# A change to a kernel

A Trainium2 kernel in Tile. Each change is traced through the code before it is run; then its result is given, and at the end why.

## The inputs

From the reference program:

~~~python
D_MODEL = 1024
BATCH = 1
SEQ = 256
DEPTH = 2
N_MIXERS = 4
D_FF = 2816
MEM_LEN = 256
X_HEADS = 4
X_HEAD_DIM = 128
X_WIDTH = X_HEADS * X_HEAD_DIM
POOL_WINDOWS = (2, 4, 8, 16)
POOL_GROUPS = len(POOL_WINDOWS)
POOL_GROUP_DIM = D_MODEL // POOL_GROUPS
DIFF_HEAD_DIM = 64
DIFF_HEADS = D_MODEL // (2 * DIFF_HEAD_DIM)
DIFF_QK = DIFF_HEADS * 2 * DIFF_HEAD_DIM
DIFF_V = DIFF_HEADS * 2 * DIFF_HEAD_DIM
Q_BLOCK = 128
MLSTM_HEADS = 4
MLSTM_HEAD_DIM = D_MODEL // MLSTM_HEADS
MLSTM_CONV = 4
MLSTM_CHUNK = 64
GLA_HEADS = 4
GLA_KEY_DIM = D_MODEL // 2 // GLA_HEADS
GLA_VALUE_DIM = D_MODEL // GLA_HEADS
GLA_GATE_RANK = 16
GLA_TAU = 16.0
GLA_CHUNK = 64
NORM_EPS = 1e-6
SUBLN_EPS = 1e-5
POOL_IN = D_MODEL + X_WIDTH
DIFF_IN = 2 * DIFF_QK + DIFF_V + X_WIDTH
MLSTM_IN = 4 * D_MODEL + 2 * MLSTM_HEADS + X_WIDTH
GLA_IN = 2 * GLA_HEADS * GLA_KEY_DIM + 2 * D_MODEL + GLA_GATE_RANK + X_WIDTH
MIX_OUT = D_MODEL + X_WIDTH
DEPTH_2 = 1
HEAD_DIM = 64
MOBA_HEADS = 8
def setup_inputs(seed=0):
    out = dict(first_inputs(seed))
    for name, value in second_inputs(seed + 1).items():
        if name != "x":
            out[name + "_2"] = value
    return out
def setup_inputs(seed=0):
    import zlib
    import numpy as np
    out = dict(_drawn_inputs(seed))
    spreads = {}
    factors = {'mem_norm_g': 6.435,
     'b_ada_2': 3.271,
     'norm_attn_2': 6.142,
     'norm_ffn_2': 6.134,
     'norm_final_2': 2.776}
    for name, (base, spread) in spreads.items():
        noise = np.random.default_rng([zlib.crc32(name.encode()), seed]).standard_normal(out[name].shape)
        drawn = base * np.exp(spread * noise) if base else spread * noise
        out[name] = __import__('jax').numpy.asarray(drawn.astype(out[name].dtype))
    for name, factor in factors.items():
        out[name] = (out[name] * factor).astype(out[name].dtype)
    return out
~~~

## The kernel

This version passes the check below. Parts that the changes do not touch are left out, as marked.

~~~python
import itertools
import math
from contextlib import ExitStack
import concourse.bass as bass
import concourse.tile as tile
from concourse import mybir
from concourse._compat import with_exitstack
F32 = mybir.dt.float32
F32R = mybir.dt.float32r
BF16 = mybir.dt.bfloat16
I32 = mybir.dt.int32
U32 = mybir.dt.uint32
AF = mybir.ActivationFunctionType
OP = mybir.AluOpType
AX = mybir.AxisListType
PSUM = bass.MemoryType.PSUM
P = 128
D = 1024
S = 256
NT = S // P
# ... lines 21 to 36 left out
def pipeline(units, order):
    for tick in range(len(units) + max(d for _, d in order)):
        for s, d in order:
            if s is None:
                yield
                continue
            n = tick - d
            if 0 <= n < len(units) and s < len(units[n]):
                units[n][s]()
        yield
@with_exitstack
def kernel_body(ctx: ExitStack, tc: tile.TileContext, A, LAY, stop=None):
    nc = tc.nc
    ctx.enter_context(tc.manual_schedule())
    V, ACT, G, PE = nc.vector, nc.scalar, nc.gpsimd, nc.tensor
    def pool(name, bufs=1, **kw):
# ... lines 53 to 58 left out
    def ptr():
        return ps.tile([P, 512], F32, name="tr", tag="tr", bufs=2)
    def psm():
        return ps.tile([P, 512], F32, name="sm", tag="sm", bufs=2)
    def small(shape, name, dt=F32, bufs=4):
        return cst.tile(shape, dt, name=name, tag=name, bufs=bufs)
    def row(ap, n=D, eng=None):
# ... lines 66 to 89 left out
    def add_weight(name, lo=0, hi=None):
        for ap, nk, w in list(chunks(name))[lo:hi]:
            items.append((ap, nk, w, None))
# ... lines 93 to 102 left out
    def split_one():
        j = st["split"]
        load_to(j + cfg["raw"])
        _, nk, w, call = items[j][:4]
# ... lines 107 to 110 left out
        else:
# ... lines 112 to 115 left out
            ACT.activation(hi[:, :n], r[:, :n], AF.Copy)
# ... lines 117 to 132 left out
    def split_more(n):
        for _ in range(n):
            split_one()
    def fetch(n):
        got, k = [], 0
        for _ in range(n):
# ... lines 139 to 148 left out
    def mm3(out, a, b, start, stop):
        PE.matmul(out, a[0], b[0], start=start, stop=False)
        PE.matmul(out, a[0], b[1], start=False, stop=False)
        PE.matmul(out, a[1], b[0], start=False, stop=stop)
    def split_evac(dst, src, scale=None, dve=False):
        hi, lo = dst
        if scale is None:
            if dve:
                V.tensor_copy(hi, src)
            else:
                ACT.activation(hi, src, AF.Copy)
            V.tensor_tensor(lo, src, hi.bitcast(F32), op=OP.subtract)
        else:
            if dve:
                V.tensor_scalar(hi, src, scale, None, op0=OP.mult)
            else:
                ACT.activation(hi, src, AF.Copy, scale=scale)
            V.scalar_tensor_tensor(lo, src, scale, hi.bitcast(F32), op0=OP.mult, op1=OP.subtract)
# ... lines 167 to 169 left out
    def proj_row(act, n, before, w=512):
        got = fetch(n)
        out = []
        for t in range(NT):
# ... lines 174 to 176 left out
            out.append(p)
        run_deferred()
        return out
    def proj_col(act, got, ct, out):
        for c, k, kt in got:
            mm3(out, c[:, k, ct * P:(ct + 1) * P], act[:, kt, :], kt == 0, kt == 7)
# ... lines 183 to 194 left out
    def drain(*gens):
        for g in gens:
            for _ in g:
                pass
    def tr(out, in_):
        PE.transpose(out, in_, ident)
    def rsq(out, ss, n, eps):
        m = small([P, 16], "ms")
        w = ss.shape[1]
        V.tensor_scalar(m[:, :w], ss, 1.0 / n, eps, op0=OP.mult, op1=OP.add)
        G.tensor_tensor(out, m[:, :w], mhalf[:, :w], op=OP.pow)
    def sumsq(src, out, scale=1.0):
        ACT.activation(junk[:, :src.shape[1]], src, AF.Square, scale=scale, accum_out=out)
    class Norm:
        deep = False
        def __init__(self, g, eng=None):
            self.g = row(g, eng=eng)
            self.rstd = small([P, NT], "rstd", bufs=3)
            self.ss = small([P, NT, 2], "ssn", bufs=2)
# ... lines 214 to 222 left out
        def T(self, t, h, dst=None):
            xg = self.xg.pop((t, h))
            p = ptr()
            for k in range(4):
                tr(p[:, k * P:(k + 1) * P], xg[:, k * P:(k + 1) * P])
            split_evac((dst or hT)[:, h * 4:h * 4 + 4, t * P:(t + 1) * P], p.rearrange("p (k t) -> p k t", k=4))
        def stats(self, t):
            s1 = small([P, 1], "ss")
            V.tensor_tensor(s1, self.ss[:, t, 0:1], self.ss[:, t, 1:2], op=OP.add)
# ... lines 232 to 237 left out
    class ModNorm:
        deep = True
        def __init__(self, i, g, hh):
# ... lines 241 to 243 left out
            self.ss = small([P, NT, 4], "ssm", bufs=2)
# ... lines 245 to 257 left out
        def stats(self, t):
            hh, ss = self.t[t], self.ss[:, t].rearrange("p (a b) -> p a b", b=2)
            s2, r, c = small([P, 2], "s2"), small([P, 1], "r2"), small([P, 1], "r3")
            V.scalar_tensor_tensor(s2[:, :1], ss[:, 0, :1], EPS, ss[:, 0, 1:], op0=OP.add, op1=OP.add)
# ... lines 262 to 265 left out
            V.tensor_tensor(s2[:, 1:], ss[:, 1, :1], ss[:, 1, 1:], op=OP.add)
            V.scalar_tensor_tensor(c, s2[:, :1], EPS, s2[:, 1:2], op0=OP.mult, op1=OP.add)
# ... lines 268 to 272 left out
            self.keep.append(keep)
        def scaled(self, t, src, c):
            hh = self.t[t]
            V.tensor_scalar(hh[:, :512], src[:, :512], c, None, op0=OP.mult)
            ACT.activation(hh[:, 512:], src[:, 512:], AF.Copy, scale=c)
        def realT(self, t):
            if self.a is None:
                self.a = small([P, 8], "ma", bufs=2)
                V.scalar_tensor_tensor(self.a, self.sc, 1.0, gains[self.i], op0=OP.add, op1=OP.mult)
            fs = []
            for h in range(2):
                p = ptr()
                for k in range(4):
                    tr(p[:, k * P:(k + 1) * P], self.t[t][:, (4 * h + k) * P:(4 * h + k + 1) * P])
                f = cst.tile([P, 512], F32, name="xg", tag="xg", bufs=2)
                for k in range(4):
                    c, q = slice(4 * h + k, 4 * h + k + 1), slice(k * P, (k + 1) * P)
                    if h:
                        ACT.activation(f[:, q], p[:, q], AF.Identity, bias=self.sh[:, c], scale=self.a[:, c])
                    else:
                        V.tensor_scalar(f[:, q], p[:, q], self.a[:, c], self.sh[:, c], op0=OP.mult, op1=OP.add)
                fs.append(f)
            for h, f in enumerate(fs):
# ... lines 296 to 300 left out
    def out_proj(act, K, groups, update, nxt, first=None):
        todo = [first] if first else []
        for h in range(2):
            p = [pmm() for _ in range(NT)]
            k0 = 0
            for gi, n in enumerate(groups):
# ... lines 307 to 327 left out
    def out_proj_k(segs, update, nxt, tail=2, ahead=None):
        p = [[pmm() for _ in range(2)] for _ in range(NT)]
        n = len(segs)
        def mm(t, h, gis, gots):
            for gi in gis:
                act, k0 = segs[gi]
                for c, k, _ in gots[gi][h]:
# ... lines 335 to 349 left out
        for t in range(NT):
            for h in range(2):
                cut = n - 1 if nxt.deep and t and h else n
                mm(t, h, range(n - tail, cut), gots)
                if cut < n:
                    was = dict(cfg)
                    cfg.update(ahead=0)
                    ahead.append(fetch(4))
# ... lines 358 to 367 left out
                if cut < n:
                    ahead.append(fetch(4))
# ... lines 370 to 373 left out
    def half_add(t, h, p):
        s = xt[t][:, h * 512:(h + 1) * 512]
        V.scalar_tensor_tensor(s, p, 0.5, s, op0=OP.mult, op1=OP.add)
    def plain_add(t, h, p):
        s = xt[t][:, h * 512:(h + 1) * 512]
        V.tensor_tensor(s, p, s, op=OP.add)
    def ada_piece(b, r):
# ... lines 381 to 384 left out
        for k in range(2):
# ... lines 386 to 388 left out
            else:
                V.scalar_tensor_tensor(acc, r[:, k], c, acc, op0=OP.mult, op1=OP.add)
        if k0 == 6:
            deferred.append(lambda: ada_sum(blk, acc))
    def ada_sum(blk, acc):
        kind, h = blk // 2, blk % 2
        p = psm()
        if kind in (2, 5):
            PE.matmul(p[0:1, :], ones[:, 0:1], acc, start=True, stop=True)
            gr = st["fp"].tile([1, 512], F32, name="gr", tag="gr", bufs=1)
            ACT.activation(gr, p[0:1, :], AF.Copy)
            nc.scalar.dma_start(gdram[kind // 3:kind // 3 + 1, h * 512:(h + 1) * 512], gr)
        else:
            for c in range(4):
                PE.matmul(p[:, c:c + 1], acc[:, c * P:(c + 1) * P], ones[:, 0:1], start=True, stop=True)
            j = kind * 8 + h * 4
            V.tensor_tensor(mod[:, j:j + 4], p[:, :4], bada[:, j:j + 4], op=OP.add)
    def bcast_rows(dst, rstd):
        p = psm()
        for t in range(NT):
            tr(p[:, t * P:(t + 1) * P], rstd[:, t:t + 1].to_broadcast([P, P]))
        ACT.activation(dst, p[:, :S], AF.Copy)
        return dst[:, None, :].to_broadcast([P, 2, S])
    def ffn(n, nxt, stk):
# ... lines 413 to 420 left out
        def finish(b, g):
            hi, lo = gT[:, 2 * b:2 * b + 2, :]
            ACT.activation(hi, g, AF.Copy)
            late.append(lambda: V.tensor_tensor(lo, g, hi.bitcast(F32), op=OP.subtract))
        s0, g0 = (fp.tile([P, 2, S], F32, name=x, tag=x, bufs=2) for x in ("silu", "gate"))
        for t, p in enumerate(proj_row(hT, 4, n.before)):
            r = n.rstd[:, t:t + 1]
            ACT.activation(s0[:, t], p[:, :256], AF.Silu, scale=r)
            V.scalar_tensor_tensor(g0[:, t], p[:, 256:], r, s0[:, t], op0=OP.mult, op1=OP.mult)
        rbb = bcast_rows(rb, n.rstd)
        for b in range(1, 11):
            s = fp.tile([P, 2, S], F32, name="silu", tag="silu", bufs=2)
            def evac(c0, m, p):
                if c0 == 0:
# ... lines 435 to 438 left out
                    if b == 1:
                        q = ptr().rearrange("p (k t) -> p k t", k=2)
                        for t in range(NT):
                            for k in range(2):
                                tr(q[:, k, t * P:(t + 1) * P], g0[:, t, k * P:(k + 1) * P])
# ... lines 444 to 448 left out
            drain(proj_cols(hT, 4, 4, evac))
        if callable(nxt):
            nxt = nxt(fp)
        if nxt.deep:
            flush()
            drain(out_proj_k([(gT, 2 * i) for i in range(11)], half_add, nxt, 3, nxt.got))
# ... lines 455 to 458 left out
    def mem_units(sp, qT, rstd, kT, v, dst, tags):
        turn = itertools.cycle(tags)
        def make(hp, t):
            e = {}
            def s0():
                p = psm()
                pv = p.rearrange("p (j m) -> p j m", j=2)
                for j in range(2):
                    PE.matmul(pv[:, j], qT[:, 2 * hp + j, t * P:(t + 1) * P], kT[:, 2 * hp + j, :], start=True, stop=True)
                rs = small([P, 1], "xscale", bufs=4)
                V.tensor_scalar(rs, rstd[:, t:t + 1], XS, None, op0=OP.mult)
                mx, nb, sm, rc = (small([P, 2], x, bufs=6) for x in ("mx", "nb", "sum", "rc"))
                V.tensor_reduce(mx, pv, axis=AX.X, op=OP.max)
                V.tensor_scalar(nb, mx, rs, -1.0, op0=OP.mult, op1=OP.mult)
                ee = sp.tile([P, 2, S], F32, name="e", tag=next(turn), bufs=1)
                for j in range(2):
                    ACT.activation(ee[:, j], pv[:, j], AF.Exp, bias=nb[:, j:j + 1], scale=rs, accum_out=sm[:, j:j + 1])
                e["e"], e["s"], e["r"] = ee, sm, rc
            def s1():
                V.reciprocal(e["r"], e["s"])
                for j in range(2):
                    V.tensor_scalar(e["e"][:, j], e["e"][:, j], e["r"][:, j:j + 1], None, op0=OP.mult)
            def s2():
                p = ptr()
                for j in range(2):
                    for m in range(2):
                        i = 2 * j + m
                        tr(p[:, i * P:(i + 1) * P], e["e"][:, j, m * P:(m + 1) * P])
                e["p"] = sp.tile([P, 4, P], F32, name="pt", tag="pt", bufs=2)
                V.tensor_copy(e["p"], p.rearrange("p (i t) -> p i t", i=4))
            def s3():
                p = ptr()
                for j in range(2):
                    for m in range(2):
                        PE.matmul(p[:, j * P:(j + 1) * P], v[:, m, (2 * hp + j) * P:(2 * hp + j + 1) * P], e["p"][:, 2 * j + m, :],
                                  start=m == 0, stop=m == 1)
                split_evac(dst[:, 2 * hp:2 * hp + 2, t * P:(t + 1) * P], p[:, :2 * P].rearrange("p (j t) -> p j t", j=2), dve=True)
            return [s0, s1, s2, s3]
        return [make(hp, t) for hp in range(2) for t in range(NT)]
    def step(*gens):
        for g in gens:
            next(g, None)
# ... lines 501 to 508 left out
    KT, VV = {}, {}
# ... lines 510 to 517 left out
    ada = list(enumerate(chunks("w_ada")))
# ... lines 519 to 538 left out
    for n in range(NE):
        while us < NE and us < AHEAD + -(-(NE - AHEAD) * (n + 1) // last):
            seq.append("u")
            us += 1
        seq.append("v")
    cnt = {"u": 0, "v": 0}
    for x_ in seq:
        n = cnt[x_]
        cnt[x_] += 1
        items.append((A["peer_u"][n], 8, P, None) if x_ == "u" else (A["peer_v"][n], 1, D, None))
# ... lines 549 to 556 left out
    V.tensor_scalar(ident, ident, 0.0, None, op0=OP.is_equal)
# ... lines 558 to 565 left out
    mrstd = small([P, NT], "mrstd", bufs=1)
    mss = small([P, NT, 2], "mss", bufs=1)
    fs = {}
    def mem_T(t, h):
        p = ptr().rearrange("p (k t) -> p k t", k=4)
        for k in range(4):
            tr(p[:, k], mt[t][:, (4 * h + k) * P:(4 * h + k + 1) * P])
        fs[t, h] = mp.tile([P, 4, P], F32, name="xg", tag="xg", bufs=4)
        V.tensor_tensor(fs[t, h], p, cols[:, 81 + 4 * h:85 + 4 * h, None].to_broadcast([P, 4, P]), op=OP.mult)
        hi, lo = mT[:, 4 * h:4 * h + 4, t * P:(t + 1) * P]
        ACT.activation(hi, fs[t, h], AF.Copy)
# ... lines 577 to 579 left out
    for h in range(2):
        lo.pop(0)()
        lo.append(mem_T(1, h))
# ... lines 583 to 585 left out
    p = [pmm() for _ in range(NT)]
    kt = 0
    for i in range(4):
        c, nk, _ = nextw()
# ... lines 590 to 595 left out
    s2 = small([P, NT], "s2")
    V.tensor_tensor(s2, mss[:, :, 0], mss[:, :, 1], op=OP.add)
# ... lines 598 to 602 left out
    for l in range(2):
        for t, p in enumerate(proj_row(mT, 4, lambda t: None) if l else p):
            ACT.activation(VV[l][:, t, :], p, AF.Copy, scale=mrstd[:, t:t + 1])
# ... lines 606 to 611 left out
        for i, _ in enumerate(proj_cols(mT, 4, 4, lambda c0, m, p, l=l: V.tensor_tensor(KT[l][:, c0:c0 + m, :], p, rbb, op=OP.mult))):
            if l == 0:
                n0.T(i // 2, i % 2)
    sng = small([P, 1], "sng", bufs=1)
    V.tensor_scalar(sng, cols[:, 80:81], 1.0 - LAM_INIT, None, op0=OP.mult)
    ll = small([P, 2], "ll", bufs=1)
    lx = lp.rearrange("p (a b) d -> p a b d", b=2)
    V.tensor_tensor(lx[:, :, 0], lx[:, :, 0], lx[:, :, 1], op=OP.mult)
    V.tensor_reduce(ll, lx[:, :, 0], axis=AX.X, op=OP.add)
    ACT.activation(ll, ll, AF.Exp)
    nlam = small([P, 1], "nlam", bufs=1)
    V.scalar_tensor_tensor(nlam, ll[:, 1:2], -LAM_INIT, ll[:, 0:1], op0=OP.add, op1=OP.subtract)
# ... lines 624 to 627 left out
    for b, lo in enumerate(BUCKET_STARTS):
        hi = BUCKET_STARTS[b + 1] if b + 1 < len(BUCKET_STARTS) else S
        G.tensor_copy(rr[:, S - hi:S - lo], tab[:, b:b + 1].to_broadcast([16, hi - lo]))
# ... lines 631 to 640 left out
    with pool("pl") as sp:
        cat = Split(sp.tile([P, 12, S], F32R, name="cat_hi"), sp.tile([P, 12, S], F32R, name="cat_lo"))
        pb = sp.tile([P, 4, 384], F32, name="poolB")
        G.dma_start(pb, A["pool_band"])
        psc = cols[:, 72:80]
        u = [sp.tile([P, D], F32, name=f"u{t}") for t in range(NT)]
        qT = sp.tile([P, 4, S], F32, name="xq")
        units = mem_units(sp, qT, n1.rstd, KT[0], VV[0], Split(cat.hi[:, 8:, :], cat.lo[:, 8:, :]), ("ea", "eb", "ec"))
        def u_part(h):
            got = fetch(4)
            for t in range(NT):
# ... lines 652 to 656 left out
                ACT.activation(u[t][:, h * 512:(h + 1) * 512], p, AF.Copy, scale=n1.rstd[:, t:t + 1])
# ... lines 658 to 660 left out
        def pooled(c0):
            p = pmm()
            for j in range(2):
                ct = c0 + j
                o = p[:, j * S:(j + 1) * S]
                PE.matmul(o, u[0][:, ct * P:(ct + 1) * P], pb[:, c0 // 2, :S], start=True, stop=False, skip_group_check=True)
                PE.matmul(o[:, P:], u[1][:, ct * P:(ct + 1) * P], pb[:, c0 // 2, S:], start=False, stop=True, skip_group_check=True)
            split_evac(hT[:, c0:c0 + 2, :], p.rearrange("p (j t) -> p j t", j=2))
        def mixed():
# ... lines 670 to 673 left out
            for ct in range(8):
                g, db = ct // 2, ct % 2
                p = psm()[:, :S]
# ... lines 677 to 679 left out
                split_evac(cat[:, ct, :], p, psc[:, ct:ct + 1])
                if ct % 2:
                    yield
        drain(u_part(0), proj_cols(hT, 4, 4, lambda c0, m, p: ACT.activation(qT[:, c0:c0 + m, :], p, AF.Copy)))
        o = out_proj_k([(cat, k) for k in range(0, 12, 2)], plain_add, n2)
        fill = itertools.chain(u_part(1), mixed(), o)
        counts = [0, 1, 1, 0, 1, 1, 1, 2] + [1] * 6
        for n, _ in zip(counts, pipeline(units, [(1, 2), (3, 3), (None, 0), (0, 0), (2, 2)])):
            for _ in range(n):
                step(fill)
        drain(fill)
# ... lines 691 to 702 left out
    with pool("df") as sp:
        cat = Split(sp.tile([P, 12, S], F32R, name="cat_hi"), sp.tile([P, 12, S], F32R, name="cat_lo"))
        nd = sp.tile([P, S], F32, name="nd")
        G.dma_start(nd, A["neg_dist"])
        v = sp.tile([P, NT, D], F32, name="v")
        qx = sp.tile([P, 4, S], F32, name="xq")
        q = [sp.tile([P, 4, S], F32, name="q", tag=f"q{b}", bufs=1) for b in range(2)]
        k = [sp.tile([P, 4, S], F32, name="k", tag=f"k{b}", bufs=1) for b in range(2)]
        rb = sp.tile([P, S], F32, name="rb")
        oh = {}
        def make(t, h):
            w = (t + 1) * P
            b = {}
            def s0():
                pc = []
                for c in range(2):
                    p = psm().rearrange("p (j s) -> p j s", j=2)
                    r = slice(c * 64, (c + 1) * 64)
                    for j in range(2):
                        PE.matmul(p[:, j, :w], q[h // 4][r, h % 4 + j, t * P:(t + 1) * P], k[h // 4][r, h % 4 + j, :w], start=True, stop=True)
                    pc.append(p)
                es, rcs, mxs, nbs, sms = [], [], [], [], []
                for c in range(2):
                    e = sp.tile([P, 2, S], F32, name="e", tag="e", bufs=6)
                    for j in range(2):
                        V.scalar_tensor_tensor(e[:, j, :w], nd[:, S - w:], 8.0 * 2.0 ** -(h + j + 1), pc[c][:, j, :w],
                                               op0=OP.mult, op1=OP.add)
                    es.append(e)
                for c in range(2):
                    e = es[c]
                    mx, nb, sm, rc = (small([P, 2], x, bufs=6) for x in ("mx", "nb", "sum", "rc"))
                    V.tensor_reduce(mx, e[:, :, :w], axis=AX.X, op=OP.max)
                    V.tensor_scalar(nb, mx, -0.125, None, op0=OP.mult)
                    for j in range(2):
                        ACT.activation(e[:, j, :w], e[:, j, :w], AF.Exp, bias=nb[:, j:j + 1], scale=0.125, accum_out=sm[:, j:j + 1])
                    sms.append(sm)
                    rcs.append(rc)
                b["e"], b["sm"], b["rc"] = es, sms, rcs
            def s1():
                es, rcs = b["e"], b["rc"]
                V.reciprocal(rcs[0], b["sm"][0])
                V.reciprocal(rcs[1], b["sm"][1])
                V.tensor_scalar(rcs[1], rcs[1], nlam, None, op0=OP.mult)
                for j in range(2):
                    V.tensor_scalar(es[1][:, j, :w], es[1][:, j, :w], rcs[1][:, j:j + 1], None, op0=OP.mult)
                for j in range(2):
                    V.scalar_tensor_tensor(es[0][:, j, :w], es[0][:, j, :w], rcs[0][:, j:j + 1], es[1][:, j, :w],
                                           op0=OP.mult, op1=OP.add)
            def s2():
# ... lines 752 to 754 left out
                for j in range(2):
                    for m in range(t + 1):
                        i = j * (t + 1) + m
                        tr(p[:, i * P:(i + 1) * P], es[0][:, j, m * P:(m + 1) * P])
                pt = sp.tile([P, 4, P], F32, name="pt", tag="pt", bufs=2)
                V.tensor_copy(pt[:, :n, :], p[:, :n * P].rearrange("p (m t) -> p m t", t=P))
                b["p"] = pt
            def s3():
                if h % 4 == 0:
                    oh[t, h // 4] = sp.tile([P, 4, P], F32, name="ov", tag="ov", bufs=2)
                ov = oh[t, h // 4]
                o = ptr()
                for j in range(2):
                    hh = h + j
                    for m in range(t + 1):
                        PE.matmul(o[:, j * P:(j + 1) * P], b["p"][:, j * (t + 1) + m, :], v[:, m, hh * P:(hh + 1) * P],
                                  start=m == 0, stop=m == t)
                ACT.activation(ov[:, h % 4:h % 4 + 2, :], o[:, :2 * P].rearrange("p (h d) -> p h d", h=2), AF.Copy)
                if h % 4 == 2:
                    b["ss"] = small([P, 4], "oss")
                    for j in range(4):
                        sumsq(ov[:, j], b["ss"][:, j:j + 1])
            def s4():
                if h % 4 == 2:
                    b["ro"] = small([P, 4], "ro")
                    rsq(b["ro"], b["ss"], P, SUBLN_EPS)
            def s5():
                if h % 4 == 2:
                    b["on"] = oh[t, h // 4]
                    V.tensor_tensor(b["on"], b["on"], b["ro"][:, :, None].to_broadcast([P, 4, P]), op=OP.mult)
            def s6():
                if h % 4 == 2:
                    p = ptr()
                    for j in range(4):
                        tr(p[:, j * P:(j + 1) * P], b["on"][:, j, :])
                    split_evac(cat[:, h - 2:h + 2, t * P:(t + 1) * P], p.rearrange("p (j t) -> p j t", j=4), sng[:, 0:1], dve=True)
            return [s0, s1, s2, s3, s4, s5, s6]
        def v_part(h):
            got = fetch(4)
            for t in range(NT):
# ... lines 795 to 799 left out
                ACT.activation(v[:, t, h * 512:(h + 1) * 512], p, AF.Copy, scale=n4.rstd[:, t:t + 1])
# ... lines 801 to 803 left out
        drain(v_part(0))
# ... lines 805 to 807 left out
        drain(qk(k[0]), qk(q[0]))
        units = [make(t, h) for g in range(2) for t in range(NT) for h in (4 * g, 4 * g + 2)]
        units += mem_units(sp, qx, n4.rstd, KT[1], VV[1], Split(cat.hi[:, 8:, :], cat.lo[:, 8:, :]), ("k0", "q0", "k1", "q1"))
        o = out_proj_k([(cat, i) for i in range(0, 12, 2)], plain_add, n5)
        fill = itertools.chain(qk(k[1]), qk(q[1]), v_part(1),
                               proj_cols(hT, 4, 4, lambda c0, m, p: ACT.activation(qx[:, c0:c0 + m, :], p, AF.Copy)), o)
        counts = [1] * 9 + [2, 0, 1, 0, 0, 2, 1, 1, 1, 0, 0] + [1, 0] * 2 + [1, 1, 0, 1, 0, 2]
        for i, _ in enumerate(pipeline(units, [(5, 6), (1, 2), (4, 4), (None, 0), (6, 6), (0, 0), (3, 3), (2, 2)])):
            for _ in range(counts[i] if i < len(counts) else 1):
                step(fill)
        drain(o)
# ... lines 819 to 822 left out
    stp = s2st.enter_context(pool("strip", side="right"))
    strip = stp.tile([P, 16, S], F32, name="strip")
    tmst = ctx.enter_context(ExitStack())
    tmp_ = tmst.enter_context(pool("flip", side="right"))
    def strips():
# ... lines 828 to 831 left out
        for b in range(9):
# ... lines 833 to 836 left out
            def turn(b=b - 1):
                p = psm()
                PE.matmul(p, flip, rs.pop(b).rearrange("p h j -> p (h j)"), start=True, stop=True)
                ACT.activation(strip[:, 2 * b:2 * b + 2, :], p.rearrange("p (h j) -> p h j", h=2), AF.Copy)
# ... lines 841 to 849 left out
    strip_hook.append(one_strip)
# ... lines 851 to 858 left out
    mvp = [pmm() for _ in range(NT)]
    iqp, ixp = pmm(), psm()
# ... lines 861 to 866 left out
    ACT.activation(ixs[:68, :S], ixp[:68, :S], AF.Copy)
    proj_col(hT, got, 0, iqp[:, :S])
    idx = []
    for t in range(NT):
        idx.append(psm())
        PE.transpose(idx[t][:, :68], ixs[:68, t * P:(t + 1) * P], ident[:68, :68])
# ... lines 873 to 875 left out
    class Gated:
        def __init__(self, g):
            self.g = g
        def __call__(self, t, h, p):
            s = slice(h * 512, (h + 1) * 512)
            tmp = cst.tile([P, 512], F32, name="xg", tag="xg", bufs=2)
            V.tensor_tensor(tmp, p, self.g[:, s], op=OP.mult)
            V.tensor_tensor(xt[t][:, s], xt[t][:, s], tmp, op=OP.add)
    atst = ctx.enter_context(ExitStack())
    sp = atst.enter_context(pool("at"))
    fut = sp.tile([P, S], F32, name="fut")
    nc.scalar.dma_start(fut, A["neg_dist"])
    iqT = sp.tile([P, 2, S], F32, name="iqT")
    ikT = sp.tile([P, S], F32, name="ikT")
    iw = sp.tile([P, NT, 4], F32, name="iw")
    M = sp.tile([P, NT, S], F32, name="M")
    yA = Split(sp.tile([P, 4, S], F32R, name="yA_hi"), sp.tile([P, 4, S], F32R, name="yA_lo"))
    yB = Split(hT.hi[:, 4:8, :], hT.lo[:, 4:8, :])
    aq = sp.tile([P, 8, S], F32, name="aq", tag="aq", bufs=1)
    ak = sp.tile([P, 8, S], F32, name="ak", tag="ak", bufs=1)
    av = sp.tile([P, NT, D], F32, name="av")
    iks = []
    for t in range(NT):
        p = idx[t]
        if t == 0:
            ACT.activation(av[:, t, :512], mvp[t], AF.Copy)
        V.tensor_scalar(iw[:, t], p[:, 64:68], 0.5, None, op0=OP.mult)
        ss, ri = small([P, 1], "ss"), small([P, 1], "r2")
        sumsq(p[:, :64], ss)
        rsq(ri, ss, 64, EPS)
        iks.append(sp.tile([P, 2, 64], F32, name="ik", tag="ik", bufs=2))
        for j in range(2):
            V.tensor_scalar(iks[t][:, j], p[:, :64], ri, None, op0=OP.mult)
    ACT.activation(iqT, iqp.rearrange("p (j t) -> p j t", j=2), AF.Copy)
    split_more(4)
    ACT.activation(av[:, 1, :512], mvp[1], AF.Copy)
    V.tensor_scalar(fut, fut, NEG / 2, NEG, op0=OP.is_lt, op1=OP.mult)
    g1 = row(gdram[0])
    gb = row(A["b_ada_2"][0, 2048:3072])
    G.tensor_tensor(g1, g1, gb, op=OP.add)
    run_deferred()
    def select(t):
        w = (t + 1) * P
        sc = sp.tile([P, S], F32, name="score", tag="score", bufs=2)
        rel = {}
        for j in range(2):
            p = psm().rearrange("p (i s) -> p i s", i=2)
            r = slice(j * 64, (j + 1) * 64)
            for i in range(2):
                PE.matmul(p[:, i, :w], iqT[r, i, t * P:(t + 1) * P], ikT[r, :w], start=True, stop=True)
            rel[j] = sp.tile([P, 2, S], F32, name="rel", tag="rel", bufs=2)
            ACT.activation(rel[j][:, :, :w], p[:, :, :w], AF.Relu)
        for h in range(4):
            x_ = rel[h % 2][:, h // 2, :w]
            c = iw[:, t, h:h + 1]
            if h == 0:
                V.tensor_scalar(sc[:, :w], x_, c, None, op0=OP.mult)
            else:
                V.scalar_tensor_tensor(sc[:, :w], x_, c, sc[:, :w], op0=OP.mult, op1=OP.add)
        V.tensor_tensor(sc[:, :w], sc[:, :w], fut[:, S - w:], op=OP.add)
        yield
        for i in range(8):
            m8 = small([P, 8], "m8")
            V.max(m8, sc[:, :w])
            V.match_replace(sc[:, :w], m8, sc[:, :w], USED)
            if i % 2:
                yield
        V.tensor_scalar(M[:, t, :w], sc[:, :w], USED, NEG, op0=OP.not_equal, op1=OP.mult)
        yield
    def col_evac(dst, b):
        return lambda c0, m, p: ACT.activation(dst[:, 4 * b + c0:4 * b + c0 + m, :], p, AF.Copy)
    def v_part():
        got = fetch(4)
        for t in range(NT):
            p = pmm()
            rows_mm(p, hT, got[:4], t, 0, 512, 8)
            yield
            rows_mm(p, hT, got[4:], t, 0, 512, 8)
            ACT.activation(av[:, t, 512:], p, AF.Copy)
            if t:
                run_deferred()
            yield
# ... lines 958 to 1018 stand in the diff
    se = [select(0), select(1)]
    for i, _ in enumerate(itertools.chain(proj_cols(hT, 4, 4, col_evac(aq, 0)), proj_cols(hT, 4, 4, col_evac(ak, 0)))):
        if i == 0:
            for t in range(NT):
                q_ = ptr()
# ... lines 1024 to 1040 stand in the diff
    got = m2.got
    def q_rows(b, t):
        p = pmm()
        rows_mm(p, hT, got[b], t, 0, 512, 8)
        return p
    p = q_rows(0, 0)
    m2.finish()
    atst.close()
    s2st.close()
    pqst = ctx.enter_context(ExitStack())
    pq = pqst.enter_context(pool("pq"))
    v16 = [pq.tile([P, 16, 16], F32, name=f"v16{t}") for t in range(NT)]
    i16 = [pq.tile([P, 16, 16], U32, name=f"i16{t}") for t in range(NT)]
    q1st = ctx.enter_context(ExitStack())
    pq1 = q1st.enter_context(pool("pq1"))
    subk = pq1.tile([P, 16, P], F32, name="subk")
    nc.scalar.dma_start(subk, A["subk"])
    def top16(jobs):
        for r in range(2):
            a, b = 8 * r, 8 * r + 8
            for v_, i_, src in jobs:
                V.max(v_[:, a:b], src)
            for v_, i_, src in jobs:
                V.max_index(i_[:, a:b], v_[:, a:b], src)
            if r == 0:
                for v_, i_, src in jobs:
                    V.match_replace(src, v_[:, a:b], src, USED)
    jobs = []
    def pop():
        if jobs:
            top16(jobs.pop(0))
    def score(b, qT, t):
        p = ptr()
        for j in range(4):
            PE.matmul(p[:, j * P:(j + 1) * P], qT[:, j, t * P:(t + 1) * P], subk[:, 4 * b + j, :], start=True, stop=True)
        sc = pq.tile([P, 4, P], F32, name="sc", tag="sc", bufs=4)
        ACT.activation(sc, p.rearrange("p (j n) -> p j n", j=4), AF.Copy)
        jobs.append([(v16[t][:, 4 * b + j], i16[t][:, 4 * b + j], sc[:, j]) for j in range(4)])
    qr = {}
    def keep_rows(b, t, p):
        qr[b, t] = pq1.tile([P, 512], F32, name="qr", tag="qr", bufs=4)
        if t:
            ACT.activation(qr[b, t], p, AF.Copy)
        else:
            V.tensor_copy(qr[b, t], p)
    def turned():
        for b in range(2):
            qT = pq1.tile([P, 4, S], F32, name="pqT", tag="pqT", bufs=2)
            for t in range(NT):
                p = ptr()
                for j in range(4):
                    tr(p[:, j * P:(j + 1) * P], qr[b, t][:, j * P:(j + 1) * P])
                ACT.activation(qT[:, :, t * P:(t + 1) * P], p.rearrange("p (j t) -> p j t", j=4), AF.Copy)
                yield
                score(b, qT, t)
                yield
    tq = turned()
    keep_rows(0, 0, p)
    keep_rows(1, 0, q_rows(1, 0))
    step(tq)
    keep_rows(0, 1, q_rows(0, 1))
    split_more(4)
    step(tq)
    keep_rows(1, 1, q_rows(1, 1))
    step(tq)
    pop()
    late_scores = []
    for b in range(2, 4):
        if b == 3:
            cfg["ahead"] = 2
        qT = pq1.tile([P, 4, S], F32, name="pqU", tag="pqU", bufs=2)
        for i, _ in enumerate(proj_cols(hT, 4, 4, lambda c0, m, p: ACT.activation(qT[:, c0:c0 + m, :], p, AF.Copy))):
            step(tq)
            if b == 2:
                step(tq)
            if late_scores:
                late_scores.pop(0)()
            pop()
        late_scores = [lambda b=b, qT=qT, t=t: score(b, qT, t) for t in range(NT)]
    for f in late_scores:
# ... lines 1121 to 1128 left out
    def s_step():
        n = len(act)
        u, _, _ = nextw()
        p = psm()[:, :S]
# ... lines 1133 to 1147 left out
    def route():
# ... lines 1149 to 1152 left out
        for t in range(NT):
            ib.append(pq2.tile([P, 16, 16], BF16, name="ib", tag="ib", bufs=2))
# ... lines 1155 to 1157 left out
            V.tensor_tensor(cand.rearrange("p h (a b) -> p h a b", a=16), vv[:, :, 0, :, None].to_broadcast([P, 8, 16, 16]),
                            vv[:, :, 1, None, :].to_broadcast([P, 8, 16, 16]), op=OP.add)
            yield 2.6
            gs.append(pq2.tile([P, 8, 16], F32, name="gs", tag="gs", bufs=2))
            pos.append(pq2.tile([P, 8, 16], U32, name="pos", tag="pos", bufs=2))
# ... lines 1163 to 1165 left out
            fl.append(pq2.tile([P, 3, P], F32, name="fl", tag="fl", bufs=2))
            gv = fl[t][:, 2].rearrange("p (h k) -> p h k", h=8)
            V.tensor_tensor(gv, gs[t], gs[t][:, :, 0:1].to_broadcast([P, 8, 16]), op=OP.subtract)
            iv = ib[t].rearrange("p (h s) k -> p h s k", s=2)
            for s_ in range(2):
# ... lines 1171 to 1175 left out
                V.tensor_tensor(e, io16[:, None].to_broadcast([P, 8, 16, 16]), pb[:, :, None, :].to_broadcast([P, 8, 16, 16]),
                                op=OP.is_equal)
                V.tensor_tensor(e, e, iv[:, :, s_, :, None].to_broadcast([P, 8, 16, 16]), op=OP.mult)
                yield 4.0
                for w in (8, 4, 2):
                    V.tensor_tensor(e[:, :, :w, :], e[:, :, :w, :], e[:, :, w:2 * w, :], op=OP.add)
                V.tensor_tensor(fl[t][:, s_].rearrange("p (h k) -> p h k", h=8), e[:, :, 0, :], e[:, :, 1, :], op=OP.add)
                yield 1.8
        for t in range(NT):
            gv = fl[t][:, 2].rearrange("p (h k) -> p h k", h=8)
            ACT.activation(fl[t][:, 2], fl[t][:, 2], AF.Exp)
            sm = small([P, 8], "gsum")
            V.tensor_reduce(sm, gv, axis=AX.X, op=OP.add)
            V.reciprocal(sm, sm)
            V.tensor_tensor(gv, gv, sm[:, :, None].to_broadcast([P, 8, 16]), op=OP.mult)
        yield 3.0
        for t in range(NT):
            p = ptr()
            for j in range(3):
                tr(p[:, j * P:(j + 1) * P], fl[t][:, j])
# ... lines 1196 to 1205 left out
    def keep_up(dt, last=FIRST):
        nonlocal clock
        clock += dt
        while len(act) < last and 1.6 * len(act) < clock:
            drain(s_step())
# ... lines 1211 to 1221 left out
    def pairs(x, ts):
        return x[:, ts].rearrange("p (g j) -> p g j", j=2)[:, :, None, :].to_broadcast([P, 4, P, 2])
    def g_onehot(bt):
        ts = slice(bt * 8, bt * 8 + 8)
        ind = io2[:, None].to_broadcast([P, 4, P, 2])
        B = gp1.tile([P, 4, P, 2], BF16, name="oh2", tag="oh2", bufs=2)
        V.tensor_tensor(B, ind, pairs(i2T, ts), op=OP.is_equal)
        e = gp1.tile([P, 4, P, 2], BF16, name="oh1", tag="oh1", bufs=1)
        V.tensor_tensor(e, ind, pairs(i1T, ts), op=OP.is_equal)
        a3 = []
        for c in range(3):
            a3.append(gp1.tile([P, 4, P, 2], BF16, name="a3", tag="a3", bufs=6))
            V.tensor_tensor(a3[c], e, pairs(gp[:, c], ts), op=OP.mult)
        return bt, B, a3
    def g_mm(bt, B, a3):
        ps_ = []
        for q in range(2):
            p = pmm().rearrange("p (t i) -> p t i", t=4)
            for t in range(4):
                k = 4 * q + t
                for c in range(3):
                    PE.matmul(p[:, t], B[:, k // 2, :, k % 2], a3[c][:, k // 2, :, k % 2], start=c == 0, stop=c == 2)
            ps_.append(p)
        return bt, ps_
    def g_out(bt, ps_):
# ... lines 1247 to 1249 left out
        for q, p in enumerate(ps_):
            ACT.activation(stage[g][:, :, o + 4 * q:o + 4 * q + 4], p.rearrange("p t i -> p i t"), AF.Copy)
# ... lines 1252 to 1299 left out
    for i, (kind, arg) in enumerate(quanta):
# ... lines 1301 to 1312 left out
        if t == 0:
# ... lines 1314 to 1316 left out
            if n == NE // 2 + 8:
                V.tensor_tensor(g2, g2, gb2, op=OP.add)
                gf = row(A["norm_final_2"], eng=nc.sync)
            vs[n], _, _ = nextw()
# ... lines 1321 to 1329 left out
    fss = small([P, NT, 2], "ssn", bufs=2)
    fr = small([P, NT], "fr", bufs=1)
# ... lines 1332 to 1334 left out
    def rms(t):
        V.scalar_tensor_tensor(fr[:, t:t + 1], fss[:, t, :1], EPS, fss[:, t, 1:], op0=OP.add, op1=OP.add)
# ... lines 1337 to 1344 left out
def _np_layout(inputs):
# ... lines 1346 to 1348 left out
    def pack(name, w, widths, kg=2, order=None):
# ... lines 1350 to 1356 left out
        parts, pieces, off, c = [], [], 0, 0
        for wd in widths:
            for k in range(0, K, kg):
                nk = min(kg, K - k)
                parts.append(w[k:k + nk, :, c:c + wd].transpose(1, 0, 2).reshape(-1))
                pieces.append((off, nk, wd))
                off += P * nk * wd
            c += wd
        out[name], lay[name] = np.concatenate(parts), pieces
# ... lines 1366 to 1397 left out
    for win in (2, 4, 8, 16):
        m = ((i <= t) & (i > t - win)) / np.minimum(t + 1, win).astype(np.float32)
        m = m.astype(np.float32) - (i == t).astype(np.float32)
        band.append(np.concatenate([m[:P], m[P:, P:]], 1))
# ... lines 1402 to 1419 left out
~~~

## The check

Each version is built for the chip and then run in the instruction-level simulator with its race detector on. The run must end, and the outputs must be finite and agree with the reference within bounds. A version can fail by a data race, a semaphore race, a deadlock, NaN or inf, wrong values, a read of memory that it has not written, or a refusal by the build. The simulator fills memory that was never written with NaN and refuses most reads of bytes that still belong to an earlier tile. Tile gives a tile its slot at its first write; tiles of one tag take their slots in the order in which the code first writes them, while other ready work may be reordered; a deadlock over slots is found when the kernel is built.

## Change 1, to the kernel above

~~~diff
--- before.py
+++ after.py
@@ -958,61 +958,57 @@
     def make(t, g):
         w = (t + 1) * P
         b = {}
+        parts = 2 if t else 1
+        heads = 4 // parts
         def s0():
-            pj = []
+            ps_ = [psm().rearrange("p (i s) -> p i s", i=2) for _ in range(2)]
             for j in range(2):
-                p = psm().rearrange("p (i s) -> p i s", i=2)
                 r = slice(j * 64, (j + 1) * 64)
                 for i in range(2):
-                    ct = 2 * g + i
-                    PE.matmul(p[:, i, :w], aq[r, ct, t * P:(t + 1) * P], ak[r, ct, :w], start=True, stop=True)
-                pj.append(p)
-            b["e"], b["s"] = [], []
-            for j in range(2):
-                bias = strip[:, 4 * g + j:4 * g + j + 3:2, S - w:]
-                e = sp.tile([P, 2, S], F32, name="e", tag="e", bufs=6)
-                V.scalar_tensor_tensor(e[:, :, :w], pj[j][:, :, :w], 0.125, bias, op0=OP.mult, op1=OP.add)
-                b["e"].append(e)
+                    PE.matmul(ps_[j][:, i, :w], aq[r, 2 * g + i, t * P:(t + 1) * P], ak[r, 2 * g + i, :w], start=True, stop=True)
+            mx, sm = (small([P, 4], x, bufs=6) for x in ("mx4", "sum4"))
+            b["e"], b["s"] = [], sm
+            for j, p in enumerate(ps_):
+                if t or j == 0:
+                    b["e"].append(sp.tile([P, 2, S], F32, name="e", tag="e", bufs=6).rearrange("p i (a s) -> p (i a) s", s=w))
+                V.scalar_tensor_tensor(b["e"][j] if t else b["e"][0][:, j:j + 3:2], p[:, :, :w], 0.125,
+                                       strip[:, 4 * g + j:4 * g + j + 3:2, S - w:], op0=OP.mult, op1=OP.add)
             if g >= 2:
-                for j in range(2):
-                    e = b["e"][j][:, :, :w]
-                    V.tensor_tensor(e, e, M[:, t, None, :w].to_broadcast([P, 2, w]), op=OP.add)
-            for j in range(2):
-                e = b["e"][j]
-                mx, nb, sm = (small([P, 2], x, bufs=6) for x in ("mx", "nb", "sum"))
-                V.tensor_reduce(mx, e[:, :, :w], axis=AX.X, op=OP.max)
-                V.tensor_scalar(nb, mx, -1.0, None, op0=OP.mult)
-                for i in range(2):
-                    ACT.activation(e[:, i, :w], e[:, i, :w], AF.Exp, bias=nb[:, i:i + 1], accum_out=sm[:, i:i + 1])
-                b["s"].append(sm)
+                for e in b["e"]:
+                    V.tensor_tensor(e, e, M[:, t, None, :w].to_broadcast([P, heads, w]), op=OP.add)
+            for k, e in enumerate(b["e"]):
+                c = k * heads
+                V.tensor_reduce(mx[:, c:c + heads], e, axis=AX.X, op=OP.max, negate=True)
+                for i in range(heads):
+                    ACT.activation(e[:, i], e[:, i], AF.Exp, bias=mx[:, c + i:c + i + 1], accum_out=sm[:, c + i:c + i + 1])
         def s1():
-            rcs = [small([P, 2], "rc", bufs=6) for _ in range(2)]
-            for j in range(2):
-                V.reciprocal(rcs[j], b["s"][j])
-            for j in range(2):
-                for i in range(2):
-                    e = b["e"][j][:, i, :w]
-                    V.tensor_scalar(e, e, rcs[j][:, i:i + 1], None, op0=OP.mult)
+            rc = small([P, 4], "rc4", bufs=6)
+            V.reciprocal(rc, b["s"])
+            for c in range(4):
+                e = b["e"][c // heads][:, c % heads]
+                if c < 2:
+                    V.tensor_scalar(e, e, rc[:, c:c + 1], None, op0=OP.mult)
+                else:
+                    ACT.activation(e, e, AF.Copy, scale=rc[:, c:c + 1])
         def s2():
-            n = 2 * (t + 1)
             b["p"] = []
-            for j in range(2):
+            for e in b["e"]:
                 p = ptr()
-                for i in range(2):
-                    for m in range(t + 1):
-                        c = i * (t + 1) + m
-                        tr(p[:, c * P:(c + 1) * P], b["e"][j][:, i, m * P:(m + 1) * P])
+                for c in range(4):
+                    i, m = divmod(c, t + 1)
+                    tr(p[:, c * P:(c + 1) * P], e[:, i, m * P:(m + 1) * P])
                 pt = sp.tile([P, 4, P], F32, name="pt", tag="pt", bufs=4)
-                V.tensor_copy(pt[:, :n, :], p[:, :n * P].rearrange("p (m t) -> p m t", t=P))
+                V.tensor_copy(pt, p.rearrange("p (m t) -> p m t", t=P))
                 b["p"].append(pt)
         def s3():
             p = psm()
             for i in range(2):
                 for j in range(2):
                     h = 4 * g + 2 * i + j
+                    pt, c = (b["p"][j], 2 * i) if t else (b["p"][0], 2 * i + j)
                     for m in range(t + 1):
                         PE.matmul(p[j * 64:(j + 1) * 64, i * P:(i + 1) * P], av[:, m, h * 64:(h + 1) * 64],
-                                  b["p"][j][:, i * (t + 1) + m, :], start=m == 0, stop=m == t)
+                                  pt[:, c + m, :], start=m == 0, stop=m == t)
             y, c = (yA, 2 * g) if g < 2 else (yB, 2 * g - 4)
             split_evac(y[:, c:c + 2, t * P:(t + 1) * P], p[:, :2 * P].rearrange("p (i t) -> p i t", i=2), dve=True)
         return [s0, s1, s2, s3]
@@ -1024,17 +1020,20 @@
                 tr(q_[:, :P], iks[t].rearrange("p a b -> p (a b)"))
                 ACT.activation(ikT[:, t * P:(t + 1) * P], q_[:, :P], AF.Copy)
         else:
-            step(*se)
-    drain(*se)
+            step(*(se if i == 1 else se[1:] if i == 7 else se[:1]))
     nhh = iter(("aq", "ak"))
     m2 = ModNorm(1, None, lambda t: sp.tile([P, D], F32, name="hh2", tag=next(nhh), bufs=1))
     o = out_proj_k([(yA, 0), (yA, 2), (yB, 0), (yB, 2)], Gated(g1), m2, 2, m2.got)
     fill = itertools.chain(proj_cols(hT, 4, 4, col_evac(aq, 1)), proj_cols(hT, 4, 4, col_evac(ak, 1)), v_part(), o)
     units = [make(t, g) for h in range(2) for t in range(NT) for g in (2 * h, 2 * h + 1)]
     counts = [1, 0] + [1] * 7 + [0, 2, 0, 1, 0, 2, 0, 1, 0, 2, 1, 0, 0]
-    for n, _ in zip(counts, pipeline(units, [(1, 2), (None, 0), (3, 3), (2, 2), (0, 0)])):
+    for i, (n, _) in enumerate(zip(counts, pipeline(units, [(1, 2), (None, 0), (3, 3), (2, 2), (0, 0)]))):
         for _ in range(n):
             step(fill)
+        if 1 <= i <= 4:
+            step(se[1])
+        elif i == 5:
+            drain(*se)
     drain(fill)
     if stop == "attn":
         return dump(xt)
~~~

### Trace

1. The diff, hunk by hunk.
- `make`: new `parts`, `heads` (t=0: 1 and 4; t=1: 2 and 2).
- `s0`: two `psm()` tiles; `mx4`, `sum4` of [P,4]; one `e` tile for t=0 and two for t=1, viewed with `s=w`; `tensor_reduce(..., negate=True)` replaces `nb`.
- `s1`: one `rc4`; columns 2 and 3 scaled on ACT.
- `s2`: four transposes and one full `pt` per `e` tile.
- `s3`: `pt, c` selection.
- Second hunk: `step(*se)` is rescheduled and `drain(*se)` moves into the pipeline loop at i == 5. This touches `M`, and tags `score`, `rel`, `m8`, `sm`.

2. The `e` view. For t=0, w=128, `"p i (a s) -> p (i a) s"` gives a=2 and shape [P,4,128]. For t=1, w=256, a=1 and the shape is [P,2,256]. In t=0, j=0 writes `[:, 0:3:2]` = slots 0,2, and j=1 writes `[:, 1:4:2]` = slots 1,3. PSUM row i of tile j is head 4g+2i+j, so slot 2i+j holds head 4g+slot. The `strip` slice gives heads 4g+j and 4g+j+2, which match i=0,1. All four slots are written before the mask add. The instruction has one PSUM input and one SBUF input, both on VectorE, which is legal.

3. Softmax statistics. For t=0, k=0, c=0: `mx[:, 0:4]` comes from the [P,4,128] view. For t=1, k=0 fills columns 0:2 and k=1 fills 2:4. The bias must be minus the maximum, and `negate=True` supplies that. The Trainium skill does not say whether the builder accepts this keyword, so it stays a residual build risk. All four `sm` columns are written by `accum_out` in both cases before `V.reciprocal(rc, b["s"])`. In `s1`, `b["e"][c // heads][:, c % heads]` is tile 0 slot c for t=0. For t=1, c=3 is tile 1 row 1, and its sum went to column 1*2+1=3. `ACT.activation(e, e, AF.Copy, scale=rc[:, c:c + 1])` takes a [P,1] fp32 pointer scale in SBUF; Tile orders it after the reciprocal.

4. `s2` and `s3`. For t=0, `divmod(c, 1)` = (c,0), so block c is slot c. `s3` reads `b["p"][0][:, 2i+j]`, head 4g+2i+j = h. For t=1, `divmod(c, 2)` gives (i,m) with c=2i+m, and `s3` reads `b["p"][j][:, 2i+m]`. All 512 columns of the `tr` bank are written before the copy. The indices agree.

5. PSUM tag `sm`, bufs=2. `s0` now creates both tiles first, but slots come at first write: `ps_[0]` at j=0, then `ps_[1]`, the same write order as before. The matmuls on rows 0:64 and 64:128 go to different tiles, hence different banks.

6. Counting the yields of `select`. Yield 1 follows the `fut` add. Yields 2 to 5 follow i=1,3,5,7 of the `max` loop. The write of `M[:, t, :w]` comes next, then yield 6. So `M[:, t]` is written during the sixth `next`.

7. How many steps does the first loop give? The body of `proj_cols` is left out. A printed use fixes its count: `n0.T(i // 2, i % 2)` enumerates `proj_cols(mT, 4, 4, ...)` over t,h in 2×2, which is four yields. The `i == 7` test fits two such calls, with i running 0..7. At i=1 both generators step, at i=2..6 `se[0]` steps, and at i=7 `se[1]` steps. `se[0]` gets 1+5=6 steps, so `M[:, 0]` is written at i=6. `se[1]` gets 2 steps. Both scores run at i=1, after `ikT` is filled for both t at i=0, and they read `iqT` and `fut`, written earlier. `score` has bufs=2 for its two live tiles. The `rel` tiles are consumed inside each first step.

8. Yields of `pipeline`. The order is (1,2), yield, (3,3), (2,2), (0,0), yield. Yield index 2k falls after `s1` of unit k-2. Index 2k+1 falls after `s0` of unit k. So `s0` of unit k is issued between index 2k and 2k+1. With 8 units and delay 3 there are 11 ticks and 22 yields. `counts` has 2+7+13=22 entries.

9. Which units read `M`? The units are 0:(t0,g0), 1:(t0,g1), 2:(t1,g0), 3:(t1,g1), 4:(t0,g2), 5:(t0,g3), 6:(t1,g2), 7:(t1,g3). The test `g >= 2` first holds at unit 4, issued between index 8 and 9. The first read of `M[:, 1]` is at unit 6, after index 12. `se[1]` gets steps 3 to 6 at indices 1..4, so `M[:, 1]` is written at index 4. `drain(*se)` at index 5 ends both generators regardless of the count in step 7. Both writes are in program order before index 8, and Tile tracks the read-after-write. Unit 4 reads `M[:, 0, :128]` and unit 6 reads `M[:, 1, :256]`, exactly the written ranges.

10. Do the deferred steps hold slots across the pipeline? Steps 2 to 6 of `select(1)` use only the second `score` tile, `m8` (bufs=4, each consumed by the next `match_replace`) and `M`. No third `score` tile is made. No PSUM tile is held. On VectorE they fall between stages and wait only on earlier VectorE work, so they close no cycle.

11. Tag `e`, bufs=6. A tile lives from `s0` at tick n to `s2` at tick n+2, and `s2` runs before `s0` within a tick. At tick 3, unit 1 is released by `s2`, unit 2 holds two tiles, and unit 3 takes two: four live. `mx4` and `sum4` are released by tick n+2, with at most three live out of six. For `pt`, bufs=4, `s3` at tick n+3 runs before `s2` of unit n+1, so at most two tiles are live. `ptr()` is evacuated at once in `s2`.

12. New ACT neighbours. The two Copy scales at tick k follow the Exps of units k-2 and k-1 and precede the `col_evac` copies from `fill`. They wait on the VectorE reciprocal, which waits on Exps issued earlier on ACT. The PE transposes later in the tick wait on these copies. Every wait points backwards in program order. The removed `nb` multiply only linked the reduce to Exp, and that edge now runs directly through `mx`.

13. Space. `mx4`, `sum4` and `rc4` add three tags of six small slots in `cst`, well under 1 KiB per partition at 32-byte padding. The total cannot be formed from the printed lines. `sp` tags keep their sizes.

14. Weighing. No index, slot or ordering fault was found. The riskiest new access is the read of `M[:, 1, None, :w]` by unit 6, closed by `step(se[1])` at indices 1..4 and by `drain(*se)` at i == 5. Next is the strided t=0 layout, closed by `(b["p"][0], 2 * i + j)`. The remaining risks are a refusal of `negate=True` or of SBUF space. The version is expected to pass.

Verdict before the run: it passes the check (chance of passing: 85 in 100).

### Result

The version passed the check. It also gave the right result on a Trainium2 chip.

## Why change 1 passed

A near version failed with a data race:

~~~text
PsumBankConflict: PSUM bank conflict (core 0): PE WRITE(sm_11496) and the earlier PE WRITE(sm_11496) both use PSUM bank 7, partitions 0-31, and nothing orders them: the earlier instruction is PE instruction #7222 and engine PE is only synchronized with PE instructions through #7148. PSUM collision: two Tensor Engine matmuls from different row tiles (stationary operands at SBUF partitions 0 and 64, tiling mode 64x128) write the same PSUM bank quadrant (partitions 0-127 and 0-127) without ordering. The PE array runs different row tiles of one tiling mode concurrently; on trn2 this is NRT error 1004 (PSUM_COLLISION) at 4 or more fp32 columns per matmul and silently wrong sums at 1-2 columns.
[cut]
~~~

From that version to this one:

~~~diff
--- before.py
+++ after.py
@@ -961,21 +961,17 @@
         parts = 2 if t else 1
         heads = 4 // parts
-        def scored():
-            ps_ = [psm() for _ in range(parts)]
+        def s0():
+            ps_ = [psm().rearrange("p (i s) -> p i s", i=2) for _ in range(2)]
             for j in range(2):
                 r = slice(j * 64, (j + 1) * 64)
                 for i in range(2):
-                    ct, c = 2 * g + i, i if t else 2 * i + j
-                    PE.matmul(ps_[j if t else 0][:, c * w:(c + 1) * w], aq[r, ct, t * P:(t + 1) * P], ak[r, ct, :w], start=True, stop=True)
-            return ps_
-        def s0():
-            ps_ = scored()
+                    PE.matmul(ps_[j][:, i, :w], aq[r, 2 * g + i, t * P:(t + 1) * P], ak[r, 2 * g + i, :w], start=True, stop=True)
             mx, sm = (small([P, 4], x, bufs=6) for x in ("mx4", "sum4"))
             b["e"], b["s"] = [], sm
-            for k, p in enumerate(ps_):
-                e = sp.tile([P, 2, S], F32, name="e", tag="e", bufs=6).rearrange("p i (a s) -> p (i a) s", s=w)
-                bias = strip[:, 4 * g + k:4 * g + k + 3:2, :] if t else strip[:, 4 * g:4 * g + 4, P:]
-                V.scalar_tensor_tensor(e, p.rearrange("p (i s) -> p i s", s=w), 0.125, bias, op0=OP.mult, op1=OP.add)
-                b["e"].append(e)
+            for j, p in enumerate(ps_):
+                if t or j == 0:
+                    b["e"].append(sp.tile([P, 2, S], F32, name="e", tag="e", bufs=6).rearrange("p i (a s) -> p (i a) s", s=w))
+                V.scalar_tensor_tensor(b["e"][j] if t else b["e"][0][:, j:j + 3:2], p[:, :, :w], 0.125,
+                                       strip[:, 4 * g + j:4 * g + j + 3:2, S - w:], op0=OP.mult, op1=OP.add)
             if g >= 2:
                 for e in b["e"]:
~~~

The easiest place to break is the score matmuls in `s0`. `r = slice(j * 64, (j + 1) * 64)` puts the stationary operand at SBUF partition 0 for j=0 and at 64 for j=1: two row tiles, both writing output partitions 0-127. The Trainium skill, page "PSUM — Partial Sum Buffer", states that different row tiles may not access one bank at the same time and that software must keep them apart; the message states the same rule.

The near version had `ps_ = [psm() for _ in range(parts)]` with `parts` = 1 at t=0, and wrote `ps_[j if t else 0][:, c * w:(c + 1) * w]`. All four matmuls, columns 0:128 to 384:512, went into one tile. The message shows both writes on `sm_11496`, bank 7, from partitions 0 and 64, unordered; these are a j=0 and a j=1 matmul at t=0, the only case in which the matmuls differ between the two versions. Disjoint columns do not help.

This version keeps `for _ in range(2)` and writes `ps_[j][:, i, :w]`, so each row tile has its own live `sm` tile and bank, as in the original loop, where `psm()` was called per j. The t=0 merge happens only in SBUF, through `b["e"][0][:, j:j + 3:2]`, slots 0,2 and 1,3, matching `2 * i + j` in `s3`.

The trace in hindsight. Step 5 decided it: rows 0:64 and 64:128 "go to different tiles, hence different banks", the property the near version lacked. Step 14 did not list it among the risks and ranked the `M` read first.

Step 10, "wait only on earlier VectorE work": this holds, since those steps touch only `sc`, `m8` and `M`, all written on VectorE. Step 10 miscounts the deferred steps as "2 to 6": by step 7, step 2 of `select(1)` runs at i == 7 of the first loop, so only steps 3 to 6 fall between pipeline stages, as step 9 has it. Step 12, "follow the Exps of units k-2 and k-1", holds. 

Step 7 rested on the left-out `proj_cols`, inferring four yields; step 9 closed that through `drain(*se)` at i == 5. The result settles both open doubts: `negate=True` builds, and the space fits.

To carry over. When a change merges PSUM outputs of matmuls whose 64-row stationary operands start at different SBUF partitions, check for every branch (here t=0 and t=1) that each row tile still writes its own PSUM tile; separate columns of one bank are not enough.
